# A change to a kernel

A Trainium2 kernel in raw Bass. Each change is traced through the code before it is run; then its result is given, and at the end why.

## The inputs

From the reference program:

~~~python
D_MODEL = 1024
BATCH = 1
SEQ = 1024
DEPTH = 2
N_MIXERS = 2
N_LRU_LAYERS = (DEPTH + 1) // 2
N_SB_LAYERS = DEPTH // 2
LRU_HEADS = max(4, D_MODEL // 64)
LRU_BLOCK = max(16, (((4 * D_MODEL) // 3) // LRU_HEADS) // 16 * 16)
LRU_WIDTH = LRU_HEADS * LRU_BLOCK
LRU_C = 8.0
CONV_WIDTH = 4
SB_HEAD_DIM = 64
SB_HEADS = max(4, D_MODEL // SB_HEAD_DIM)
SB_WIDTH = SB_HEADS * SB_HEAD_DIM
Q_BLOCK = 128
RMS_EPS = 1e-6
kernel_name = "hybrid_rglru_stickbreaking_trunk"
_drawn_inputs = setup_inputs
def setup_inputs(seed: int = 0) -> dict:
    key = jax.random.key(seed)
    ks = jax.random.split(key, 12)
    f32 = jnp.float32
    x = jax.random.normal(ks[0], (BATCH, SEQ, D_MODEL), f32)
    norm_g = 1.0 + 0.02 * jax.random.normal(ks[1], (DEPTH, D_MODEL), f32)
    final_norm_g = 1.0 + 0.02 * jax.random.normal(ks[2], (D_MODEL,), f32)
    lru_w_in = jax.random.normal(ks[3], (N_LRU_LAYERS, D_MODEL, 2 * LRU_WIDTH), f32) * D_MODEL ** -0.5
    lru_conv_w = jax.random.normal(ks[4], (N_LRU_LAYERS, CONV_WIDTH, LRU_WIDTH), f32) * CONV_WIDTH ** -0.5
    lru_conv_b = 0.01 * jax.random.normal(ks[5], (N_LRU_LAYERS, LRU_WIDTH), f32)
    lru_w_gates = jax.random.normal(ks[6], (N_LRU_LAYERS, LRU_HEADS, LRU_BLOCK, 2 * LRU_BLOCK), f32) * LRU_BLOCK ** -0.5
    lru_b_gates = 0.01 * jax.random.normal(ks[7], (N_LRU_LAYERS, LRU_HEADS, 2 * LRU_BLOCK), f32)
    u = jax.random.uniform(ks[8], (N_LRU_LAYERS, LRU_WIDTH), f32, minval=0.9, maxval=0.999)
    a0 = u ** (1.0 / LRU_C)
    lru_lambda = jnp.log(a0) - jnp.log1p(-a0)
    lru_w_out = jax.random.normal(ks[9], (N_LRU_LAYERS, LRU_WIDTH, D_MODEL), f32) * LRU_WIDTH ** -0.5
    sb_w_in = jax.random.normal(ks[10], (N_SB_LAYERS, D_MODEL, 4 * SB_WIDTH), f32) * D_MODEL ** -0.5
    sb_w_out = jax.random.normal(ks[11], (N_SB_LAYERS, SB_WIDTH, D_MODEL), f32) * SB_WIDTH ** -0.5
    return {"x": x, "norm_g": norm_g, "final_norm_g": final_norm_g,
            "lru_w_in": lru_w_in, "lru_conv_w": lru_conv_w, "lru_conv_b": lru_conv_b,
            "lru_w_gates": lru_w_gates, "lru_b_gates": lru_b_gates, "lru_lambda": lru_lambda,
            "lru_w_out": lru_w_out, "sb_w_in": sb_w_in, "sb_w_out": sb_w_out}
def setup_inputs(seed=0):
    import zlib
    import numpy as np
    out = dict(_drawn_inputs(seed))
    spreads = {}
    factors = {'norm_g': 3.594, 'final_norm_g': 2.784, 'lru_b_gates': 8.0}
    for name, (base, spread) in spreads.items():
        noise = np.random.default_rng([zlib.crc32(name.encode()), seed]).standard_normal(out[name].shape)
        drawn = base * np.exp(spread * noise) if base else spread * noise
        out[name] = __import__('jax').numpy.asarray(drawn.astype(out[name].dtype))
    for name, factor in factors.items():
        out[name] = (out[name] * factor).astype(out[name].dtype)
    return out
~~~

## The kernel

This version passes the check below. Parts that the changes do not touch are left out, as marked.

~~~python
import concourse.bass as bass
from concourse import mybir
from contextlib import ExitStack
P = 128
T = 1024
D = 1024
KD = D // P
HALF = 512
LRU = 1280
LT = LRU // P
GRP = 5
EPS = 1e-6
N_IN = 2 * LT
N_GATE = N_IN + 2 * KD
PAIRS = 8
HD = 64
N_QKV = N_GATE + PAIRS
# ... lines 18 to 24 stand in the diff
PAR = 104
def build(nc, xT, params, weights, w_gate, kept, out):
    F32, F32R, BF16 = mybir.dt.float32, mybir.dt.float32r, mybir.dt.bfloat16
    ALU, ACT = mybir.AluOpType, mybir.ActivationFunctionType
    ctx = ExitStack()
    with ctx:
        def sb(name, shape, dt=F32):
            return ctx.enter_context(nc.sbuf_tensor(name, shape, dt))
        def sem(name):
            return ctx.enter_context(nc.semaphore(name))
        class Count:
            def __init__(self, name, credit=0):
                self.sem, self.credit = sem(name), credit
            def after(self, t):
                return self.sem, t + 1 + self.credit
        split = sb("split", [P, 22 * T], F32R)
        h_hi, h_lo = split[:, 0:KD * T], split[:, KD * T:2 * KD * T]
        xb_hi, xb_lo = split[:, 16 * T:19 * T], split[:, 19 * T:22 * T]
        rows = sb("rows", [P, LT * T])
        w_stage = sb("w_stage", [P, D])
        w_hi = sb("w_hi", [P, 2, D], F32R)
        w_lo = sb("w_lo", [P, 2, D], F32R)
        scale = sb("scale", [P, T])
        par = sb("par", [P, PAR])
        tiny = sb("tiny", [P, 7, LT])
        ones = sb("ones", [P, 1])
        eps = sb("eps", [P, 1])
        zero = sb("zero", [P, 1])
        ident = sb("ident", [P, P])
# ... lines 54 to 56 left out
        with ExitStack() as turn:
            def tb(name, shape, dt=F32):
                return turn.enter_context(nc.sbuf_tensor(name, shape, dt))
# ... lines 60 to 66 left out
        with ExitStack() as turn:
            q_pair = tb("q_pair", [P, 2, 2, T], F32R)
            v_pair = tb("v_pair", [P, 2, KD, 2, P], F32R)
            att = tb("att", [P, KD, 2, P], F32R)
            fail = tb("fail", [P, 2, T + 1])
            proj = tb("proj", [P, T])
            o_part = tb("o_part", [P, 2, P])
        with ExitStack() as turn:
            fin_sum = tb("fin_sum", [P, T])
            fin_sq = tb("fin_sq", [P, 2, T])
            fin_x = tb("fin_x", [P, 2, T])
            fin_out = tb("fin_out", [P, KD, T])
        k_pair = split[:, 16 * T:20 * T].rearrange("p (s h n) -> p s h n", s=2, h=2)
        k_low = split[:, 20 * T:22 * T].rearrange("p (s n) -> p s n", s=2)
        beta = rows[:, 8 * T:10 * T].rearrange("p (s n) -> p s n", s=2)
        sq_buf = {0: (gated[:, 2, :], gated), 1: (gated[:, 2, :], gated), 2: (fin_sum[:, :], fin_sq)}
        ps = [ctx.enter_context(nc.psum_tensor(f"ps{i}", [P, T], F32)) for i in range(4)]
        x_loaded = [sem(f"x_loaded{i}") for i in range(KD)]
        par_loaded, w_loaded, gw_loaded, x1_kept = sem("par_loaded"), sem("w_loaded"), sem("gw_loaded"), sem("x1_kept")
        xs_loaded = [sem("xs_loaded0"), sem("xs_loaded1")]
        x1_loaded = [sem("x1_loaded0"), sem("x1_loaded1")]
        stored = sem("stored")
        act_step, dve_step, pool_step, decay_ready, consts = (
            sem("act_step"), sem("dve_step"), sem("pool_step"), sem("decay_ready"), sem("consts"))
        w_hi_ready, w_lo_ready, w_used = Count("w_hi_ready"), Count("w_lo_ready"), Count("w_used", 2)
        gw_hi_ready, gw_lo_ready = Count("gw_hi_ready"), Count("gw_lo_ready", 1)
        sq_ready, sq_added = Count("sq_ready"), Count("sq_added")
        sums_done, root_done, rstd_ready, rstd_spread, scale_ready = (
            Count("sums_done"), Count("root_done"), Count("rstd_ready"), Count("rstd_spread"), Count("scale_ready"))
        hhi_ready, hlo_ready = Count("hhi_ready"), Count("hlo_ready")
        taps_ready, conv_done = Count("taps_ready", 1), Count("conv_done", 1)
        xbhi_ready, xblo_ready = Count("xbhi_ready"), Count("xblo_ready", 2)
        gated_done, gsig_done, gsilu_done = Count("gated_done", 1), Count("gsig_done"), Count("gsilu_done")
        ri_done, ri_sig, root_ready, lru_done = Count("ri_done", 2), Count("ri_sig", 1), Count("root_ready"), Count("lru_done", 2)
        yhi_act, ylo_pool, ylo_dve = Count("yhi_act"), Count("ylo_pool"), Count("ylo_dve")
        x1_done = Count("x1_done", 2)
        pg_done, bsig_done, silu_done = Count("pg_done", 2), Count("bsig_done"), Count("silu_done", 2)
# ... lines 104 to 110 stand in the diff
        ohi_ready, olo_ready = Count("ohi_ready"), Count("olo_ready")
        half_used, half_x2, half_sq, half_gain = Count("half_used"), Count("half_x2"), Count("half_sq"), Count("half_gain")
        x2_done, gain_done, fin_dve, fin_pool = Count("x2_done", 2), Count("gain_done"), Count("fin_dve"), Count("fin_pool")
        credited = [w_used, gw_lo_ready, taps_ready, conv_done, xblo_ready, gated_done, ri_done, ri_sig, lru_done,
                    x1_done, pg_done, silu_done, alo_done, av_done, o_done, x2_done]
        class Chain:
            def __init__(self, eng, s):
                self.eng, self.s, self.base, self.k = eng, s, 0, 0
            def __call__(self, ins):
                self.k += 1
                ins.then_inc(self.s, 1)
                self.eng.wait_ge(self.s, self.base + self.k)
            def enter(self, i, per):
                self.start, self.per = self.base + self.k, per
                self.base, self.k = self.start + i * per, 0
            def leave(self, trips):
                assert self.k == self.per, (self.k, self.per)
                self.base, self.k = self.start + trips * self.per, 0
        def at(t, n=T):
            return slice(t * n, t * n + n)
        def dram_tile(src, t):
            return src[bass.ds(t, 1)].rearrange("a p n -> p (a n)")
        def y_col(c):
            return (c * T, (KD + c) * T) if c < KD else ((8 + c) * T, (10 + c) * T)
        Y_POOL = range(GRP, LT - 1)
        def y_split(c):
            return ylo_pool.after(c - GRP) if c in Y_POOL else ylo_dve.after(c if c < GRP else GRP)
        PLAN, r = [], 0
        for u in range(UNITS):
# ... lines 140 to 160 stand in the diff
            def load_weights(n, width=D):
                sp.wait_ge(*w_lo_ready.after(n - 1))
                sp.dma_start(w_stage[:, 0:width], dram_tile(weights, n)[:, 0:width]).then_inc(w_loaded, 16)
            sp.dma_start(par[:, :], params).then_inc(par_loaded, 16)
            sp.dma_start(w_stage[:, :], weights[0]).then_inc(w_loaded, 16)
            for k in range(KD):
                sp.dma_start(rows[:, at(k)], xT[k]).then_inc(x_loaded[k], 16)
            load_weights(1)
            with sp.Fori(0, 2) as g:
                for j in range(GRP):
                    J = g * GRP + j
                    sp.wait_ge(*gw_lo_ready.after(J - 1))
                    sp.dma_start(gw_stage[:, :], dram_tile(w_gate, J)).then_inc(gw_loaded, 16)
                    for m in range(2):
                        load_weights(J * 2 + m + 2)
            def residual_load(dt, q):
                sp.wait_ge(*x1_done.after(dt - 2))
                sp.dma_start(work[:, q, :], dram_tile(xT, dt)).then_inc(xs_loaded[q], 16)
            for n in range(N_IN + 2, N_IN + 4):
                load_weights(n, GRP * P)
            sp.wait_ge(*lru_done.after(LT - 1))
            with sp.Fori(0, KD // 2 - 1) as i:
                for q in range(2):
                    dt = i * 2 + q
                    residual_load(dt, q)
                    for m in range(2):
                        load_weights(dt * 2 + m + N_IN + 4, GRP * P)
# ... lines 188 to 196 left out
            sp.wait_ge(*olo_ready.after(PAIRS - 1))
            def last_loads(dt, q, more):
                sp.wait_ge(*x2_done.after(dt - 2))
                sp.dma_start(fin_x[:, q, :], dram_tile(kept, dt)).then_inc(x1_loaded[q], 16)
                if more:
# ... lines 202 to 207 left out
            for half in range(2):
                for k in (0, 1, 3, 2):
                    sp.wait_ge(*(fin_pool.after(half) if k == 3 else fin_dve.after(3 * half + k)))
                    sp.dma_start(out[2 * k:2 * k + 2].rearrange("k p n -> p k n")[:, :, at(half, HALF)],
                                 fin_out[:, 2 * k:2 * k + 2, at(half, HALF)]).then_inc(stored, 16)
            sp.wait_ge(stored, 16 * KD)
        @block.gpsimd
        def _(pool):
# ... lines 216 to 222 left out
            link(nc.gpsimd.memset(ident[:, :], 0.0))
            nc.gpsimd.affine_select(out=ident[:, :], in_=ident[:, :], compare_op=ALU.not_equal, fill=1.0,
                                    base=0, pattern=[[-1, P]], channel_multiplier=1).then_inc(consts, 1)
            pool.wait_ge(consts, 5)
            nc.gpsimd.tensor_copy(ident_b[:, :], ident[:, :]).then_inc(consts, 1)
# ... lines 228 to 230 left out
            def low(dst, src, hi):
                return nc.gpsimd.tensor_tensor(dst, src, hi.bitcast(F32), ALU.subtract)
            def weight_lo(n, m, width=D):
                pool.wait_ge(*w_hi_ready.after(n))
                low(w_lo[:, m, 0:width], w_stage[:, 0:width], w_hi[:, m, 0:width]).then_inc(w_lo_ready.sem, 1)
# ... lines 236 to 242 left out
            for J in range(LT):
                weight_lo(J * 2 + 2, 0)
                pool.wait_ge(*xbhi_ready.after(J))
                low(xb_lo[:, at(J % 3)], conv[:, J % 3, :], xb_hi[:, at(J % 3)]).then_inc(xblo_ready.sem, 1)
                weight_lo(J * 2 + 3, 1)
                pool.wait_ge(*gw_hi_ready.after(J))
                low(gw_lo[:, :], gw_stage[:, :], gw_hi[:, :]).then_inc(gw_lo_ready.sem, 1)
                pool.wait_ge(*gsig_done.after(J))
                nc.gpsimd.tensor_tensor(gated[:, J % 3, :], gated[:, J % 3, :], rows[:, at(J)], ALU.mult).then_inc(gsilu_done.sem, 1)
            for c in Y_POOL:
                hi, lo = y_col(c)
                pool.wait_ge(*yhi_act.after(c))
                low(split[:, lo:lo + T], rows[:, at(c)], split[:, hi:hi + T]).then_inc(ylo_pool.sem, 1)
# ... lines 256 to 263 left out
            def silu(p, m):
                pool.wait_ge(*bsig_done.after(p))
                nc.gpsimd.tensor_tensor(rows[:, at(p) if isinstance(p, int) else bass.ts(p, T)],
                                        rows[:, at(p) if isinstance(p, int) else bass.ts(p, T)], beta[:, m, :],
# ... lines 268 to 272 left out
            with pool.Fori(1, PAIRS // 2) as i:
# ... lines 274 to 276 left out
            def k_lower(p, s, h):
                pool.wait_ge(*khi_done.after(p))
                own = slice(h * HD, h * HD + HD)
                low(k_low[own, s, :], proj[own, :], k_pair[own, s, h, :]).then_inc(klo_done.sem, 1)
                pool.wait_ge(*klo_done.after(2 * p + h))
            def weight_lo_half(n, m, half):
                if half == 0:
                    pool.wait_ge(*w_hi_ready.after(n))
                ins = low(w_lo[:, m, at(half, HALF)], w_stage[:, at(half, HALF)], w_hi[:, m, at(half, HALF)])
                if half == 1:
                    ins.then_inc(w_lo_ready.sem, 1)
            def attend(p, u):
                lo = left(u)
                pool.wait_ge(*scan_done.after(p * UNITS + u))
                nc.gpsimd.tensor_tensor(beta[:, u % 2, lo:T], beta[:, u % 2, lo:T], fail[:, u % 2, lo + 1:T + 1],
                                        ALU.mult).then_inc(att_done.sem, 1)
            def pair(i, s, more):
                p = i * 2 + s
                for e in range(1, UNITS + 1):
                    if e + 1 < UNITS:
                        attend(p, e + 1)
                    elif more:
                        attend(p + 1, e + 1 - UNITS)
                    if more and e in (K_AT + 3, K_AT + 4):
                        pool.wait_ge(*att_done.after(p * UNITS + e + 1))
                        k_lower(p + 1, 1 - s, e - K_AT - 3)
                    for half in range(2):
                        if more and e in W_LO_AT[half]:
                            c = 3 * s + W_LO_AT[half].index(e) + N_QKV + 5
                            weight_lo_half(i * 6 + c, c % 2, half)
            weight_lo(N_QKV + 2, 0)
            pool.wait_ge(*w_lo_ready.after(N_QKV + 2))
            k_lower(0, 0, 0)
            k_lower(0, 0, 1)
            weight_lo(N_QKV + 3, 1)
            attend(0, 0)
            weight_lo(N_QKV + 4, 0)
            attend(0, 1)
            with pool.Fori(0, PAIRS // 2 - 1) as i:
                for s in range(2):
                    pair(i, s, True)
            pair(PAIRS // 2 - 1, 0, True)
            pair(PAIRS // 2 - 1, 1, False)
# ... lines 320 to 322 left out
            for half in range(2):
                cols = at(half, HALF)
# ... lines 325 to 327 left out
                rms = scale[:, cols].rearrange("p (a n) -> p a n", a=1).to_broadcast([P, 2, HALF])
                nc.gpsimd.tensor_tensor(fin_out[:, KD - 2:KD, cols], x, rms, ALU.mult).then_inc(fin_pool.sem, 1)
        @block.scalar
        def _(act):
            link = Chain(act, act_step)
            def weight_hi(n, m, width=D):
                act.wait_ge(w_loaded, (n + 1) * 16)
                act.wait_ge(*w_used.after(n - 2))
                nc.scalar.copy(w_hi[:, m, 0:width], w_stage[:, 0:width]).then_inc(w_hi_ready.sem, 1)
# ... lines 337 to 347 left out
            def keep_scale(t):
                act.wait_ge(*rstd_spread.after(t))
                nc.scalar.copy(scale[:, :], ps[2][:, :]).then_inc(scale_ready.sem, 1)
# ... lines 351 to 362 left out
            def y_high(c):
# ... lines 364 to 366 left out
                nc.scalar.copy(split[:, hi:hi + T], rows[:, at(c)]).then_inc(yhi_act.sem, 1)
# ... lines 368 to 379 left out
            for J in range(LT):
# ... lines 381 to 384 left out
                nc.scalar.copy(xb_hi[:, at(J % 3)], conv[:, J % 3, :]).then_inc(xbhi_ready.sem, 1)
# ... lines 386 to 393 left out
                nc.scalar.copy(gw_hi[:, :], gw_stage[:, :]).then_inc(gw_hi_ready.sem, 1)
# ... lines 395 to 408 left out
            for i in range(KD // 2):
                n = N_IN + 4 * i + 2
                last = i == KD // 2 - 1
# ... lines 412 to 414 left out
                if last:
# ... lines 416 to 418 left out
                for q in range(2):
                    weight_hi(n + 2 + q, q, D if last else GRP * P)
# ... lines 421 to 423 left out
            for k in range(GRP, KD):
                h_high(k, PAR_G + KD)
            weight_hi(N_GATE + 2, 0)
            root(1)
            keep_scale(1)
            weight_hi(N_GATE + 3, 1)
            def gate_sigmoid(p, m):
                act.wait_ge(*pg_done.after(p))
                act.wait_ge(*silu_done.after(p - 2))
                nc.scalar.activation(beta[:, m, :], rows[:, at(p) if isinstance(p, int) else bass.ts(p, T)], ACT.Sigmoid).then_inc(bsig_done.sem, 1)
            gate_sigmoid(0, 0)
            gate_sigmoid(1, 1)
            with act.Fori(1, PAIRS // 2) as i:
                for m in range(2):
                    gate_sigmoid(i * 2 + m, m)
                    weight_hi(i * 2 + m + N_GATE + 2, m)
            def q_high(p, s):
                act.wait_ge(*proj_done.after(p * 3))
                for h in range(2):
                    own = slice(h * HD, h * HD + HD)
                    ins = nc.scalar.copy(q_pair[own, s, h, :], proj[own, :])
                ins.then_inc(qhi_done.sem, 1)
            def k_high(p, s):
                act.wait_ge(*proj_done.after(p * 3 + 1))
                for h in range(2):
                    own = slice(h * HD, h * HD + HD)
# ... lines 450 to 457 stand in the diff
                act.wait_ge(*z_ready.after(U))
# ... lines 459 to 465 stand in the diff
                h, bank = k // 4, k % 2
                act.wait_ge(*av_done.after(p * UNITS + 2 * k + 1))
                act.wait_ge(*o_done.after(p * KD + k - 1))
                nc.scalar.copy(o_part[h * HD:h * HD + HD, :, :],
                               ps[3][HD:P, at(bank, HALF)].rearrange("p (u x n) -> p u x n", u=2, x=2)[:, :, 0, :]).then_inc(opart_done.sem, 1)
# ... lines 471 to 491 stand in the diff
                        sigmoids(p + 1, e + 2 - UNITS)
                    if e % 2 == 0:
                        o_second(p, e // 2 - 1)
                    if more and e == Q_AT + 1:
                        q_high(p + 1, 1 - s)
                    if more and e == K_AT + 1:
                        k_high(p + 1, 1 - s)
                    if more and e in W_HI_AT:
                        c = 3 * s + W_HI_AT.index(e) + N_QKV + 5
                        weight_hi(i * 6 + c, c % 2)
                    if more and e == V_AT + 2:
                        v_high(p + 1, 1 - s)
                    if not more and e == 1:
                        act.wait_ge(*w_used.after(N_OUT2 - 1))
                    for c in range(PAIRS - 1):
                        if not more and e == SPLIT_AT[c]:
                            o_high(c)
            q_high(0, 0)
            weight_hi(N_QKV + 2, 0)
            k_high(0, 0)
            weight_hi(N_QKV + 3, 1)
            sigmoids(0, 0, False)
            weight_hi(N_QKV + 4, 0)
            sigmoids(0, 1, False)
            v_high(0, 0)
            att_high(0, 0, True)
            sigmoids(0, 2)
            with act.Fori(0, PAIRS // 2 - 1) as i:
                for s in range(2):
                    pair(i, s, True)
            pair(PAIRS // 2 - 1, 0, True)
            pair(PAIRS // 2 - 1, 1, False)
            o_high(PAIRS - 1)
# ... lines 525 to 531 left out
            for half in range(2):
                x2 = rows[:, (KD - 1) * T + half * HALF:(KD - 1) * T + half * HALF + HALF]
                act.wait_ge(*half_x2.after(half))
                nc.scalar.activation(fin_sq[:, 1, at(half, HALF)], x2, ACT.Square).then_inc(half_sq.sem, 1)
# ... lines 536 to 540 left out
                nc.scalar.copy(scale[:, at(half, HALF)], ps[2][:, at(half, HALF)]).then_inc(scale_ready.sem, 1)
        @block.vector
        def _(dve):
            link = Chain(dve, dve_step)
            def low(dst, src, hi):
                return nc.vector.tensor_tensor(dst, src, hi.bitcast(F32), ALU.subtract)
# ... lines 547 to 562 left out
            low(w_lo[:, 1, :], w_stage[:, :], w_hi[:, 1, :]).then_inc(w_lo_ready.sem, 1)
# ... lines 564 to 612 left out
            def y_low(c):
                dve.wait_ge(*yhi_act.after(c))
                hi, lo = y_col(c)
                low(split[:, lo:lo + T], rows[:, at(c)], split[:, hi:hi + T]).then_inc(ylo_dve.sem, 1)
# ... lines 617 to 623 left out
            for dt in range(KD):
                i, q = divmod(dt, 2)
# ... lines 626 to 631 left out
                if dt:
                    add_square(dt, 1)
            for k in range(GRP, KD):
                h_lower(k, PAR_G + KD, 1)
            invert(1)
            link(nc.vector.memset(fail[:, :, T:T + 1], 1.0))
            dve.wait_ge(x1_kept, 16 * KD)
            dve.wait_ge(*scale_ready.after(1))
            with dve.Fori(0, PAIRS // 2) as i:
                for m in range(2):
                    p = i * 2 + m
                    dve.wait_ge(*w_used.after(p + N_GATE))
                    nc.vector.tensor_tensor(rows[:, bass.ts(p, T)], ps[m][:, :], scale[:, :], ALU.mult).then_inc(pg_done.sem, 1)
            def scaled(n, bank=0):
                dve.wait_ge(*w_used.after(n))
                nc.vector.tensor_tensor(proj[:, :], ps[bank][:, :], scale[:, :], ALU.mult).then_inc(proj_done.sem, 1)
            def q_low(p, s):
                dve.wait_ge(*qhi_done.after(p))
                for h in range(2):
                    own, other = slice(h * HD, h * HD + HD), slice(HD - h * HD, 2 * HD - h * HD)
                    ins = low(q_pair[other, s, h, :], proj[own, :], q_pair[own, s, h, :])
                ins.then_inc(qlo_done.sem, 1)
            def k_double(p, s):
                dve.wait_ge(*khi_done.after(p))
                for h in range(2):
                    own, other = slice(h * HD, h * HD + HD), slice(HD - h * HD, 2 * HD - h * HD)
# ... lines 658 to 666 stand in the diff
                keys = fail[:, u % 2, lo:T][:, ::-1]
                nc.vector.tensor_tensor_scan(keys, keys, zero[:, :].to_broadcast([P, T - lo]), 1.0, ALU.mult, ALU.add).then_inc(scan_done.sem, 1)
            def o_lower(p):
                dve.wait_ge(*ohi_ready.after(p))
                low(h_lo[:, at(p)], rows[:, at(p)], h_hi[:, at(p)]).then_inc(olo_ready.sem, 1)
            def o_join(p, k):
                h, bank = k // 4, k % 2
                own = slice(h * HD, h * HD + HD)
                v_hi = ps[3][0:HD, at(bank, HALF)].rearrange("p (u x n) -> p u x n", u=2, x=2)
                part = o_part[own, :, :]
                dve.wait_ge(*opart_done.after(p * KD + k))
                link(nc.vector.tensor_tensor(part, v_hi[:, :, 1, :], part, ALU.add))
# ... lines 679 to 716 stand in the diff
                            o_lower(c)
            scaled(N_QKV)
            q_low(0, 0)
            dve.wait_ge(*qlo_done.after(0))
            scaled(N_QKV + 1, 1)
            k_double(0, 0)
            products(0, 0)
            dve.wait_ge(*klo_done.after(1))
            scaled(N_QKV + 2)
            products(0, 1)
            v_low(0, 0)
            att_low(0, 0)
            with dve.Fori(0, PAIRS // 2 - 1) as i:
                link.enter(i, 4 * KD)
                for s in range(2):
                    pair(i, s, True)
                link.leave(PAIRS // 2 - 1)
            pair(PAIRS // 2 - 1, 0, True)
            pair(PAIRS // 2 - 1, 1, False)
            o_lower(PAIRS - 1)
            dve.wait_ge(*olo_ready.after(PAIRS - 1))
            for dt in range(KD - 1):
                dve.wait_ge(*w_used.after(N_OUT2 + dt))
                dve.wait_ge(x1_loaded[dt % 2], 16 * (dt // 2 + 1))
                nc.vector.tensor_tensor(rows[:, at(dt)], ps[dt % 2][:, :], fin_x[:, dt % 2, :], ALU.add).then_inc(x2_done.sem, 1)
                if dt:
                    add_square(dt, 2)
            def last_x2(half):
                cols = at(half, HALF)
                dve.wait_ge(*half_used.after(half))
                dve.wait_ge(x1_loaded[1], 16 * (KD // 2))
                nc.vector.tensor_tensor(rows[:, (KD - 1) * T + half * HALF:(KD - 1) * T + half * HALF + HALF], ps[1][:, cols],
# ... lines 749 to 753 left out
            def finish(half, pairs):
                cols = at(half, HALF)
                dve.wait_ge(*scale_ready.after(2 + half))
                dve.wait_ge(*gain_done.after(KD - 2))
                for k in pairs:
                    x = rows[:, 2 * k * T:2 * k * T + 2 * T].rearrange("p (k n) -> p k n", k=2)[:, :, cols]
                    rms = scale[:, cols].rearrange("p (a n) -> p a n", a=1).to_broadcast([P, 2, HALF])
# ... lines 761 to 769 left out
        def _(pe):
# ... lines 771 to 776 left out
            def spread(t, blocks=range(KD)):
                pe.wait_ge(*rstd_ready.after(t))
                for k in blocks:
                    ins = nc.tensor.matmul(ps[2][:, at(k, P)], rstd[:, k:k + 1].to_broadcast([P, P]), ident[:, :],
                                           start=True, stop=True)
                ins.then_inc(rstd_spread.sem, 1)
            def tile_product(dst, wh, wl, hi, lo, first, last):
                for s in range(2):
                    cols = at(s, HALF)
                    nc.tensor.matmul(dst[:, cols], wh, split[:, hi + s * HALF:hi + s * HALF + HALF], start=first, stop=False)
                    nc.tensor.matmul(dst[:, cols], wh, split[:, lo + s * HALF:lo + s * HALF + HALF], start=False, stop=False)
                for s in range(2):
                    ins = nc.tensor.matmul(dst[:, at(s, HALF)], wl, split[:, hi + s * HALF:hi + s * HALF + HALF], start=False, stop=last)
                return ins
            def chunk(m, c, dst):
                return tile_product(dst, w_hi[:, m, at(c, P)], w_lo[:, m, at(c, P)], c * T, (KD + c) * T, c == 0, c == KD - 1)
            def project(n, m, dst, ready=None, midway=None):
                pe.wait_ge(*w_lo_ready.after(n))
                for c in range(KD):
# ... lines 796 to 799 left out
                    ins = chunk(m, c, dst)
# ... lines 801 to 826 left out
            for q in range(2):
                pe.wait_ge(*w_lo_ready.after(N_IN + q))
# ... lines 829 to 831 left out
                ins.then_inc(w_used.sem, 1)
            for q in range(2):
                pe.wait_ge(*w_lo_ready.after(N_IN + 2 + q))
                for c in range(GRP, LT - 1):
                    pe.wait_ge(*y_split(c))
                    y_chunk(q, c)
            pe.wait_ge(*y_split(LT - 1))
            for q in range(2):
                y_chunk(q, LT - 1).then_inc(w_used.sem, 1)
            with pe.Fori(1, KD // 2) as i:
                for m in range(2):
                    for q in range(2):
                        pe.wait_ge(*w_lo_ready.after(i * 4 + 2 * m + q + N_IN))
                        if m == 0:
                            pe.wait_ge(*x1_done.after(i * 2 + q - 2))
                        for c in range(m * GRP, m * GRP + GRP):
                            ins = y_chunk(q, c)
                        ins.then_inc(w_used.sem, 1)
            pe.wait_ge(*x1_done.after(KD - 2))
            project(N_GATE, 0, ps[0], lambda c: hlo_ready.after(KD + c))
            sums(1)
            pe.wait_ge(*x1_done.after(KD - 1))
            project(N_GATE + 1, 1, ps[1], midway={KD // 2: lambda: spread(1)})
            with pe.Fori(1, PAIRS // 2) as i:
                for m in range(2):
                    pe.wait_ge(*pg_done.after(i * 2 + m - 2))
# ... lines 858 to 874 stand in the diff
            def scores(p, s, u):
                h, b = PLAN[u][1:3]
                lo = T - (b + 1) * P
                own, blk = slice(h * HD, h * HD + HD), at(b, P)
                if u == 0:
                    pe.wait_ge(*qlo_done.after(p))
                    pe.wait_ge(*klo_done.after(2 * p + 1))
                    pe.wait_ge(*kdup_done.after(p))
                for a, e in ((max(lo, HALF), T), (lo, HALF)):
                    if a >= e:
                        continue
                    keys = slice(a - lo, e - lo)
                    nc.tensor.matmul(ps[1][:, a:e], q_pair[:, s, h, blk], k_pair[:, s, h, keys], start=True, stop=False)
                    ins = nc.tensor.matmul(ps[1][:, a:e], q_pair[own, s, h, blk], k_low[own, s, keys], start=False, stop=e < T)
# ... lines 889 to 922 stand in the diff
                    pe.wait_ge(*sig_done.after(p * UNITS + e + 1))
                    if e + 2 < UNITS:
                        scores(p, s, e + 2)
                    else:
                        scores(p + 1, 1 - s, e + 2 - UNITS)
            def pair(i, s, more):
# ... lines 929 to 942 stand in the diff
                        pe.wait_ge(*w_lo_ready.after(N_OUT2 + 1))
                        pe.wait_ge(*sig_done.after(p * UNITS + UNITS - 1))
# ... lines 945 to 951 stand in the diff
            project(N_QKV, 0, ps[0])
            pe.wait_ge(*pg_done.after(PAIRS - 1))
            project(N_QKV + 1, 1, ps[1])
            pe.wait_ge(*proj_done.after(0))
            project(N_QKV + 2, 0, ps[0], midway={KD - 1: lambda: scores(0, 0, 0)})
# ... lines 957 to 966 stand in the diff
                chunk(1, c, ps[1])
            pe.wait_ge(*olo_ready.after(PAIRS - 1))
            for m in range(2):
                chunk(m, KD - 1, ps[m]).then_inc(w_used.sem, 1)
            with pe.Fori(1, KD // 2 - 1) as i:
                for q in range(2):
                    pe.wait_ge(*x2_done.after(i * 2 + q - 2))
                    project(i * 2 + q + N_OUT2, q, ps[q])
            pe.wait_ge(*x2_done.after(KD - 4))
            project(N_ALL - 2, 0, ps[0])
            def half_sums(half):
                pe.wait_ge(*sq_added.after(3 * KD - 5))
                pe.wait_ge(*half_sq.after(half))
                for k in range(half * KD // 2, (half + 1) * KD // 2):
                    nc.tensor.matmul(ps[3][:, k:k + 1], fin_sum[:, at(k, P)], ones[:, :], start=True, stop=False)
                    ins = nc.tensor.matmul(ps[3][:, k:k + 1], fin_sq[:, 1, at(k, P)], ones[:, :], start=False, stop=True)
                ins.then_inc(sums_done.sem, 1)
            pe.wait_ge(*x2_done.after(KD - 3))
            pe.wait_ge(*w_lo_ready.after(N_ALL - 1))
            for half in range(2):
                cols = at(half, HALF)
                for c in range(KD):
                    if half == 1 and c == 3:
                        half_sums(0)
                    if half == 1 and c == 6:
                        spread(2, range(KD // 2))
                    m_hi = h_hi[:, c * T + half * HALF:c * T + half * HALF + HALF]
                    m_lo = h_lo[:, c * T + half * HALF:c * T + half * HALF + HALF]
# ... lines 995 to 1000 left out
def kernel(**inputs):
# ... lines 1002 to 1037 left out
    for name, v in host.items():
        v = np.ascontiguousarray(v)
        arrays[f"in_{name}"] = v
        args.append(nc.dram_tensor(f"in_{name}", v.shape, mybir.dt.from_np(v.dtype), kind="ExternalInput").ap())
    out = nc.dram_tensor("out_dram", (KD, P, T), mybir.dt.float32, kind="ExternalOutput").ap()
    kept = nc.dram_tensor("kept_x1", (KD, P, T), mybir.dt.float32, kind="Internal").ap()
# ... lines 1044 to 1046 left out
~~~

## The check

Each version is built for the chip and then run in the instruction-level simulator with its race detector on. The run must end, and the outputs must be finite and agree with the reference within bounds. A version can fail by a data race, a semaphore race, a deadlock, NaN or inf, wrong values, a read of memory that it has not written, or a refusal by the build. The simulator fills memory that was never written with NaN and refuses most reads of bytes that still belong to an earlier tile.

## Change 1, to the kernel above

~~~diff
--- before.py
+++ after.py
@@ -18,7 +18,8 @@
 N_OUT2 = N_QKV + 3 * PAIRS
 N_ALL = N_OUT2 + KD
 UNITS = 16
-ROUNDS = 24
+V_ROUNDS = 2
+ROUNDS = 24 + V_ROUNDS
 SCALE = HD ** -0.5
 MASKED = -1e30
 PAR_G, PAR_CW, PAR_CB, PAR_BR, PAR_BI, PAR_LAM, PAR_FG = 0, 16, 56, 66, 76, 86, 96
@@ -104,7 +105,6 @@
         proj_done = Count("proj_done")
         qhi_done, qlo_done = Count("qhi_done"), Count("qlo_done")
         khi_done, klo_done, kdup_done = Count("khi_done"), Count("klo_done"), Count("kdup_done")
-        vturn_done, vhi_done, vlo_done = Count("vturn_done"), Count("vhi_done"), Count("vlo_done")
         z_ready, sig_done, scan_done, att_done = Count("z_ready"), Count("sig_done"), Count("scan_done"), Count("att_done")
         turn_done, ahi_done, alo_done = Count("turn_done"), Count("ahi_done"), Count("alo_done", 2)
         av_done, opart_done, o_done = Count("av_done", 1), Count("opart_done"), Count("o_done", 2)
@@ -140,21 +140,29 @@
             h, b = divmod(u, KD)
             b = KD - 1 - b if h else b
             PLAN.append((u, h, b, r, b // 4 + 1))
-            r += b // 4 + 1
+            r += b // 4 + 1 + (V_ROUNDS if u == UNITS - 2 else 0)
         assert r == ROUNDS
         PLACE = [3, 4, 0, 4, 0, 0, 0, 0, 0, 0, 0, 0, 0, 4, 0, 2]
         EARLY = (14, 15, 0)
         for u in EARLY:
             mine, last = (set(range(PLACE[x], PLACE[x] + PLAN[x][2] + 1)) for x in (u, (u - 1) % UNITS))
             assert not mine & last and max(mine) < KD
-        FILL = [1, 2, 2, 1, 2, 2, 2, 2, 2, 2, 2, 2, 2, 0, 0, 0]
+        FILL = [1, 1, 2, 2, 1, 2, 2, 2, 2, 2, 2, 1, 1, 1, 1, 1]
         assert sum(FILL) == 3 * KD
-        Q_AT, K_AT, V_AT = 4, 8, 12
+        AHEAD = 13
+        FILLED = sum(FILL[AHEAD:])
+        Q_AT, K_AT, V_AT = 3, 7, 12
         W_HI_AT = (Q_AT + 1, K_AT + 1, V_AT + 1)
         W_LO_AT = (Q_AT + 1, K_AT + 1, V_AT + 2), (Q_AT + 2, K_AT + 2, V_AT + 3)
         SPLIT_AT, OUT_AT = (1, 1, 2, 2, 3, 3, 4), (2, 3, 5, 7, 9, 11, 12)
         def left(u):
             return T - (PLAN[u % UNITS][2] + 1) * P
+        def round_of(p, e, last=False):
+            return p * ROUNDS + V_ROUNDS + PLAN[e % UNITS][3] + e // UNITS * ROUNDS - (V_ROUNDS if last and e == UNITS - 1 else 0)
+        def v_round(p):
+            return (p - 1) * ROUNDS + V_ROUNDS + PLAN[UNITS - 2][3] + PLAN[UNITS - 2][4] if not isinstance(p, int) or p else 0
+        def v_bank(p, x):
+            return (PLAN[UNITS - 1][3] + x) % 2 if not isinstance(p, int) or p else x
         block = ctx.enter_context(nc.Block())
         @block.sync
         def _(sp):
@@ -450,8 +458,10 @@
                     ins = nc.scalar.copy(k_pair[own, s, h, :], proj[own, :])
                 ins.then_inc(khi_done.sem, 1)
             def v_high(p, s):
-                act.wait_ge(*vturn_done.after(p))
-                nc.scalar.copy(v_pair[:, s, :, :, 0:HD], ps[0][:, :].rearrange("p (k h d) -> p k h d", k=KD, h=2)).then_inc(vhi_done.sem, 1)
+                for x in range(V_ROUNDS):
+                    act.wait_ge(*turn_done.after(v_round(p) + x))
+                    nc.scalar.copy(v_pair[:, s, 4 * x:4 * x + 4, :, 0:HD], ps[2][:, at(v_bank(p, x), HALF)].rearrange(
+                        "p (k h d) -> p k h d", k=4, h=2)).then_inc(ahi_done.sem, 1)
             def sigmoids(p, u, free=True):
                 lo = left(u)
                 U = p * UNITS + u
@@ -459,7 +469,7 @@
                 if free:
                     prev = PLAN[(u - 2) % UNITS]
                     act.wait_ge(*att_done.after(U - 2))
-                    act.wait_ge(*turn_done.after(p * ROUNDS + (prev[3] + prev[4] - 1 - (ROUNDS if u < 2 else 0))))
+                    act.wait_ge(*turn_done.after(p * ROUNDS + V_ROUNDS + (prev[3] + prev[4] - 1 - (ROUNDS if u < 2 else 0))))
                 nc.scalar.activation(fail[:, u % 2, lo:T], ps[1][:, lo:T], ACT.Sigmoid, scale=-SCALE)
                 nc.scalar.activation(beta[:, u % 2, lo:T], ps[1][:, lo:T], ACT.Sigmoid, scale=SCALE).then_inc(sig_done.sem, 1)
             def o_second(p, k):
@@ -471,21 +481,20 @@
             def o_high(p):
                 act.wait_ge(*o_done.after(p * KD + KD - 1))
                 nc.scalar.copy(h_hi[:, at(p)], rows[:, at(p)]).then_inc(ohi_ready.sem, 1)
-            def att_high(p, e, first=False):
+            def att_high(p, e, first=False, last=False):
                 h, b, r, n = PLAN[e % UNITS][1:]
                 if not first:
                     act.wait_ge(*av_done.after(p * UNITS + e - (2 if e % UNITS in EARLY else 1)))
-                r += e // UNITS * ROUNDS
                 for x in range(n):
                     cnt, bank, place = min(4, b + 1 - 4 * x), (r + x) % 2, PLACE[e % UNITS] + 4 * x
-                    act.wait_ge(*turn_done.after(p * ROUNDS + r + x))
+                    act.wait_ge(*turn_done.after(round_of(p, e, last) + x))
                     nc.scalar.copy(att[:, place:place + cnt, 0, :],
                                    ps[2][:, bank * HALF:bank * HALF + cnt * P].rearrange("p (k n) -> p k n", k=cnt)).then_inc(ahi_done.sem, 1)
             def pair(i, s, more):
                 p = i * 2 + s
                 for e in range(1, UNITS + 1):
                     if e < UNITS or more:
-                        att_high(p, e)
+                        att_high(p, e, last=not more)
                     if e + 2 < UNITS:
                         sigmoids(p, e + 2)
                     elif more:
@@ -658,9 +667,10 @@
                     ins = nc.vector.tensor_copy(k_pair[other, s, h, :], k_pair[own, s, h, :].bitcast(F32))
                 ins.then_inc(kdup_done.sem, 1)
             def v_low(p, s):
-                dve.wait_ge(*vhi_done.after(p))
-                low(v_pair[:, s, :, :, HD:P], ps[0][:, :].rearrange("p (k h d) -> p k h d", k=KD, h=2),
-                    v_pair[:, s, :, :, 0:HD]).then_inc(vlo_done.sem, 1)
+                for x in range(V_ROUNDS):
+                    dve.wait_ge(*ahi_done.after(v_round(p) + x))
+                    low(v_pair[:, s, 4 * x:4 * x + 4, :, HD:P], ps[2][:, at(v_bank(p, x), HALF)].rearrange(
+                        "p (k h d) -> p k h d", k=4, h=2), v_pair[:, s, 4 * x:4 * x + 4, :, 0:HD]).then_inc(alo_done.sem, 1)
             def products(p, u):
                 lo = left(u)
                 dve.wait_ge(*sig_done.after(p * UNITS + u))
@@ -679,38 +689,38 @@
                 link(nc.vector.tensor_tensor(part, v_hi[:, :, 0, :], part, ALU.add))
                 dst = rows[own, bass.ds(p * T + min(PLAN[2 * k][2], PLAN[2 * k + 1][2]) * P, 2 * P)]
                 nc.vector.tensor_tensor(dst, dst, part.rearrange("p u n -> p (u n)"), ALU.mult).then_inc(o_done.sem, 1)
-            def att_low(p, e):
+            def att_low(p, e, last=False):
                 h, b, r, n = PLAN[e % UNITS][1:]
-                r += e // UNITS * ROUNDS
                 for x in range(n):
                     cnt, bank, place = min(4, b + 1 - 4 * x), (r + x) % 2, PLACE[e % UNITS] + 4 * x
-                    dve.wait_ge(*ahi_done.after(p * ROUNDS + r + x))
+                    dve.wait_ge(*ahi_done.after(round_of(p, e, last) + x))
                     low(att[:, place:place + cnt, 1, :],
                         ps[2][:, bank * HALF:bank * HALF + cnt * P].rearrange("p (k n) -> p k n", k=cnt),
                         att[:, place:place + cnt, 0, :]).then_inc(alo_done.sem, 1)
             def pair(i, s, more):
                 p = i * 2 + s
                 for e in range(1, UNITS + 1):
+                    if more and e == V_AT + 1:
+                        dve.wait_ge(*klo_done.after(2 * p + 3))
+                        scaled(i * 6 + 3 * s + 5 + N_QKV)
                     if e + 1 < UNITS:
                         products(p, e + 1)
                     elif more:
                         products(p + 1, e + 1 - UNITS)
                     if e < UNITS or more:
-                        att_low(p, e)
+                        att_low(p, e, last=not more)
                     if e % 2 == 0:
                         o_join(p, e // 2 - 1)
-                    if more and e in (Q_AT, K_AT, V_AT + 1):
-                        kind = (Q_AT, K_AT, V_AT + 1).index(e)
+                    if more and e in (Q_AT, K_AT):
+                        kind = (Q_AT, K_AT).index(e)
                         if kind == 1:
                             dve.wait_ge(*qlo_done.after(p + 1))
-                        if kind == 2:
-                            dve.wait_ge(*klo_done.after(2 * p + 3))
                         scaled(i * 6 + 3 * s + 3 + kind + N_QKV)
                     if more and e == Q_AT + 2:
                         q_low(p + 1, 1 - s)
                     if more and e == K_AT + 2:
                         k_double(p + 1, 1 - s)
-                    if more and e == V_AT + 3:
+                    if more and e == V_AT + 2:
                         v_low(p + 1, 1 - s)
                     for c in range(PAIRS - 1):
                         if not more and e == SPLIT_AT[c]:
@@ -858,17 +868,19 @@
                     project(i * 2 + m + N_GATE, m, ps[m])
             def turn_v(p):
                 pe.wait_ge(*proj_done.after(p * 3 + 2))
-                for k in range(KD):
-                    ins = nc.tensor.transpose(ps[0][:, at(k, P)], proj[:, at(k, P)], ident[:, :])
-                ins.then_inc(vturn_done.sem, 1)
+                for x in range(V_ROUNDS):
+                    pe.wait_ge(*alo_done.after(v_round(p) + x - 2))
+                    for y in range(4 * x, 4 * x + 4):
+                        ins = nc.tensor.transpose(ps[2][:, at(v_bank(p, x) * 4 + y % 4, P)], proj[:, at(y, P)], ident[:, :])
+                    ins.then_inc(turn_done.sem, 1)
             def fill(i, s, u):
                 p = i * 2 + s + 1
                 for x in range(sum(FILL[:u]), sum(FILL[:u + 1])):
-                    kind, ch = divmod(x, KD)
+                    kind, ch = divmod(x + FILLED, KD)
                     c = 3 * s + 3 + kind + N_QKV
                     if ch == 0:
                         pe.wait_ge(*w_lo_ready.after(i * 6 + c))
-                        pe.wait_ge(*(vlo_done.after(p - 1) if kind == 0 else proj_done.after(p * 3 + kind - 1)))
+                        pe.wait_ge(*proj_done.after(p * 3 + kind - 1))
                     ins = chunk(c % 2, ch, ps[0])
                     if ch == KD - 1:
                         ins.then_inc(w_used.sem, 1)
@@ -889,34 +901,32 @@
                     if e == T:
                         ins = nc.tensor.matmul(ps[1][:, T - P:T], ident_b[:, :], mask[:, :], start=False, stop=True)
                 ins.then_inc(z_ready.sem, 1)
-            def turn(p, u):
+            def turn(p, u, last=False):
                 h, b, r, n = PLAN[u][1:]
                 pe.wait_ge(*att_done.after(p * UNITS + u))
                 lo = left(u)
                 for x in range(n):
                     bank = (r + x) % 2
-                    pe.wait_ge(*alo_done.after(p * ROUNDS + r + x - 2))
+                    pe.wait_ge(*alo_done.after(round_of(p, u, last) + x - 2))
                     for y in range(4 * x, min(4 * x + 4, b + 1)):
                         ins = nc.tensor.transpose(ps[2][:, bank * HALF + (y % 4) * P:bank * HALF + (y % 4) * P + P],
                                                   beta[:, u % 2, lo + y * P:lo + y * P + P], ident[:, :])
                     ins.then_inc(turn_done.sem, 1)
-            def values(p, s, u):
+            def values(p, s, u, last=False):
                 h, b, r, n = PLAN[u][1:]
                 bank = (u // 2) % 2
                 if u % 2 == 0:
                     pe.wait_ge(*o_done.after(p * KD + u // 2 - 2))
-                if u == 0:
-                    pe.wait_ge(*vlo_done.after(p))
                 col = bank * HALF + (b % 2) * 2 * P
                 for x in range(n):
-                    pe.wait_ge(*alo_done.after(p * ROUNDS + r + x))
+                    pe.wait_ge(*alo_done.after(round_of(p, u, last) + x))
                     for y in range(4 * x, min(4 * x + 4, b + 1)):
                         ins = nc.tensor.matmul(ps[3][:, col:col + 2 * P], v_pair[:, s, y, h, :],
                                                att[:, PLACE[u] + y, :, :].rearrange("p x n -> p (x n)"), start=y == 0, stop=y == b)
                 ins.then_inc(av_done.sem, 1)
             def prepare(p, s, e, more):
                 if e < UNITS:
-                    turn(p, e)
+                    turn(p, e, not more)
                 elif more:
                     turn(p + 1, 0)
                 if e + 2 < UNITS or more:
@@ -929,14 +939,14 @@
                 p = i * 2 + s
                 for u in range(UNITS):
                     early = (u + 1) % UNITS in EARLY
-                    if more:
+                    if more and (u < AHEAD or more == "all"):
                         fill(i, s, u)
                     if more and u == V_AT + 2:
                         turn_v(p + 1)
                     if not more and u in OUT_AT:
                         if u == OUT_AT[0]:
                             pe.wait_ge(*w_lo_ready.after(N_OUT2))
-                            pe.wait_ge(*vlo_done.after(PAIRS - 1))
+                            pe.wait_ge(*proj_done.after(3 * PAIRS - 1))
                         pe.wait_ge(*olo_ready.after(OUT_AT.index(u)))
                         chunk(0, OUT_AT.index(u), ps[0])
                     if not more and u == UNITS - 1:
@@ -945,7 +955,7 @@
                         chunk(1, 0, ps[1])
                     if early:
                         prepare(p, s, u + 1, more)
-                    values(p, s, u)
+                    values(p, s, u, not more)
                     if not early:
                         prepare(p, s, u + 1, more)
             pe.wait_ge(*pg_done.after(PAIRS - 2))
@@ -957,10 +967,13 @@
             pe.wait_ge(*sig_done.after(0))
             scores(0, 0, 1)
             turn_v(0)
+            pe.wait_ge(*w_lo_ready.after(N_QKV + 3))
+            for c in range(FILLED):
+                chunk(1, c, ps[0])
             prepare(0, 0, 0, True)
             with pe.Fori(0, PAIRS // 2 - 1) as i:
                 for s in range(2):
-                    pair(i, s, True)
+                    pair(i, s, "all")
             pair(PAIRS // 2 - 1, 0, True)
             pair(PAIRS // 2 - 1, 1, False)
             for c in range(1, KD - 1):
~~~

### Trace

1. The hunks in order.
   - Constants: `V_ROUNDS = 2`, `ROUNDS` 24 to 26.
   - Semaphores `vturn_done`, `vhi_done`, `vlo_done` go.
   - The plan: a gap of two rounds after unit 14, a new `FILL`, `AHEAD`, `FILLED`, `Q_AT` 3, `K_AT` 7, and the helpers `round_of`, `v_round`, `v_bank`.
   - ACT: `v_high` reads `ps[2]` in two halves and counts on `ahi_done`; `sigmoids` and `att_high` get new round numbers.
   - DVE: `v_low` likewise on `alo_done`; the V `scaled` moves to the top of e=13, `v_low` to e=14.
   - PE: `turn_v` writes `ps[2]` and counts on `turn_done`; `fill` is shifted by `FILLED`; `turn`/`values` renumbered; prologue chunks into `ps[0]`.

2. Round numbers. n is 1 for units 0-3 and 12-15, 2 for 4-11. r is 0,1,2,3,4,6,8,10,12,14,16,18,20,21,22, then 23+2=25 for unit 15, ending at 26, so `assert r == ROUNDS` holds. `round_of(0, 0)` is 2, unit 13 is 23, unit 14 is 24, `v_round(1)` is 25 and 26, unit 15 is 27, and `round_of(1, 0)` is 28. V of pair 0 takes 0 and 1. In pair 7 with `last`, unit 14 is 182+24 and unit 15 is 182+27-2=182+25. No number is skipped or doubled.

3. Do banks alternate with rounds? `v_bank` for p>0 gives (25+x)%2 = 1, 0. Unit 14 has bank 0 (r=22), V banks 1 and 0, unit 15 bank 1, next unit 0 bank 0. For p=0 V has 0, 1, then unit 0 has 0. In pair 7, unit 14 bank 0 is followed by unit 15 bank 1. Every round has the bank of its parity, so the `alo_done.after(round - 2)` waits guard the right bank.

4. Each counter assumes issue in round order. PE: `turn(p,14)` in `prepare` at u=13 (early), `turn_v(p+1)` at u=14, then `prepare(15)`, then `turn(p+1,0)` at u=15. ACT: `att_high(p,14)` at e=14, `v_high` at the end of e=14, `att_high(p,15)` at e=15. DVE: `att_low(p,14)`, then `v_low` under `e == V_AT + 2`, then `att_low(p,15)`. The prologue has V first on all three. Each of the three counters is raised by one engine in its loop, besides the two start credits of `alo_done`, so a reached count names one round.

5. The shifted fill. Running sums of `FILL`: 1,2,4,6,7,9,11,13,15,17,19,20,21,22,23,24; `FILLED` is 3. With x+3: Q ends at x=4 (u=3), K at x=12 (u=7), V at x=20 (u=12). x=21..23 at u=13..15 are kind 3, chunks 0-2 of the next Q. The prologue supplies these three for pair 0 with `chunk(1, c, ps[0])`; weight N_QKV+3=47 is odd, slot 1, matching `c % 2`. Kind 3 of s=0 has c=50, slot 0; next s=1 kind 0 has c=3+3+44=50. For s=1, c=53 at i equals 47+6 at i+1. The last "all" trip (i=2, s=1) opens N_QKV+21, which `pair(3, 0, True)` continues from chunk 3; that pair stops at `AHEAD`.

6. Are weights there in time? ACT writes index 0,1,2 of `W_HI_AT` = 4, 8, 13; with base=N_QKV+3s these are base+5,+6,+7. Their `w_used.after(n - 2)` names base+3 (u=3), base+4 (u=7), base+5 (u=12). Lows come at 4/5, 8/9, 14/15. Kind 2 starts at x=13, u=8, after base+5; kind 3 at u=13 needs base+6, ready after e=9; K at u=3 of the next pair needs the former base+7. Overwriting slot of base+6 by n=base+8 waits for that Q to finish. No cycle.

7. Could PE at u=13 block on `proj_done.after(p*3+2)`? DVE raises it at the top of e=13, needing `klo_done` (pool e=10 and 11) and `w_used` of u=12. DVE's e=12 needs sigmoid 13, turn 12 and o_part 5, all from PE work before u=13. At u=3, chunk x=5 waits for the Q scaling at DVE e=3, whose `att_low(p,3)` needs `turn(p,3)` from u=2. At u=8, K scaling at e=7 is likewise reachable. These waits close.

8. `turn_v` at u=14. x=0 waits for round 23 (unit 13), x=1 for round 24 (unit 14). `att_high(p,14)` waits `av_done` of unit 12, since 14 is in `EARLY`. ACT e=14 then runs `sigmoids(p+1,0)`, whose scores were issued at u=13, and `o_second(p,6)`, which needs values(13), issued before u=14. Then `v_high` runs; DVE's `o_join(6)` is fed and `v_low` follows. `turn(p,15)` waits round 25, `turn(p+1,0)` round 26. All advance.

9. Is `proj` still safe? The Q scaling of the next pair overwrites it at e=3, waiting for `w_used` of a matmul issued after the V transposes; the Trainium skill's TensorE page says matmuls complete in program order. K scaling waits `qlo_done`, which follows `qhi_done`. V scaling waits both `klo_done` counts.

10. `values` loses its `vlo_done` wait. For unit 0 it waits `alo_done` at round 28 for p=1, past V's 25 and 26; DVE raised those after `ahi_done`, so both halves of `v_pair` are written. The slot's former reader, `values(p-1, ., 15)`, precedes `turn_v(p+1)` on PE, and `v_high` waits for that `turn_done`.

11. `ps[0]` loses its guard too: Q chunks formerly waited for V reads there. V no longer lands there; chunk 0 waits for V's `proj_done`, and `turn_v(0)` has already waited for `proj_done.after(2)` in the prologue. Pair 7's output chunks wait `proj_done.after(23)`. Does `ps[2]` still hold the spread scale? DVE waits `scale_ready.after(1)` before any projection scaling, hence before `turn_v(0)`.

12. `sigmoids` release: for u=1, p*26+2+25+1-1-26 = p*26+1, which is the prior pair's unit 15 (27). For u=0 it is the prior unit 14. For u=2, p*26+2. All match.

13. Operands: each `v_high` half is [128, 4, 2, 64] against 512 fp32, one bank, at `at(v_bank, HALF)`; the transposes write bank*4 + y%4 blocks of 128, the same 512 columns. ACT and DVE may read PSUM. DVE takes one PSUM input and one SBUF input. The one-bank limit and the single-PSUM-input rule in the Trainium skill's PSUM page are met. `link.enter(i, 4 * KD)` still fits 2 links × 8 × 2 = 32.

14. Prologue: `turn_v(0)` waits `alo_done.after(-2)` = 1, met by the credit of 2. w_lo of N_QKV+3 comes from the pool before `attend(0,0)`, and ACT's copy precedes `sigmoids(0,0)`. `prepare(0,0,0)` waits round 0 of `alo_done`, from `v_low`. Nothing circular. Whether left-out lines still name a removed semaphore is not visible; no printed line does.

15. Weighing: no fault was found. The riskiest new access is the V transpose into the `ps[2]` banks shared with the attention turns, closed by `pe.wait_ge(*alo_done.after(v_round(p) + x - 2))` together with matching round order on the three engines. The forecast is a pass.

Verdict before the run: it passes the check (chance of passing: 90 in 100).

### Result

The version passed the check.

## Why change 1 passed

A near version failed with a data race:

~~~text
PsumBankConflict: PSUM bank conflict (core 0): PE WRITE(ps2) and the earlier Activation READ(ps2) both use PSUM bank 4, partitions 0-31, and nothing orders them: the earlier instruction is Activation instruction #195 and engine PE is only synchronized with Activation instructions through #194.
Prior Instruction I-1408 : ACT TensorCopy wait:S[turn_done]>=2 out=[dt.float32r@v_pair_set+1024:[[4096, 128], [128, 8], [1, 64]]] in=[dt.float32@ps2_set:[[1024, 128], [1, 512]]]  update:S[ahi_done]++1
[cut]
~~~

From that version to this one:

~~~diff
--- before.py
+++ after.py
@@ -162,4 +162,6 @@
         def v_round(p):
             return (p - 1) * ROUNDS + V_ROUNDS + PLAN[UNITS - 2][3] + PLAN[UNITS - 2][4] if not isinstance(p, int) or p else 0
+        def v_bank(p, x):
+            return (PLAN[UNITS - 1][3] + x) % 2 if not isinstance(p, int) or p else x
         block = ctx.enter_context(nc.Block())
         @block.sync
@@ -459,5 +461,5 @@
                 for x in range(V_ROUNDS):
                     act.wait_ge(*turn_done.after(v_round(p) + x))
-                    nc.scalar.copy(v_pair[:, s, 4 * x:4 * x + 4, :, 0:HD], ps[2][:, at((PLAN[UNITS - 1][3] + x) % 2, HALF)].rearrange(
+                    nc.scalar.copy(v_pair[:, s, 4 * x:4 * x + 4, :, 0:HD], ps[2][:, at(v_bank(p, x), HALF)].rearrange(
                         "p (k h d) -> p k h d", k=4, h=2)).then_inc(ahi_done.sem, 1)
             def sigmoids(p, u, free=True):
@@ -668,5 +670,5 @@
                 for x in range(V_ROUNDS):
                     dve.wait_ge(*ahi_done.after(v_round(p) + x))
-                    low(v_pair[:, s, 4 * x:4 * x + 4, :, HD:P], ps[2][:, at((PLAN[UNITS - 1][3] + x) % 2, HALF)].rearrange(
+                    low(v_pair[:, s, 4 * x:4 * x + 4, :, HD:P], ps[2][:, at(v_bank(p, x), HALF)].rearrange(
                         "p (k h d) -> p k h d", k=4, h=2), v_pair[:, s, 4 * x:4 * x + 4, :, 0:HD]).then_inc(alo_done.sem, 1)
             def products(p, u):
@@ -870,5 +872,5 @@
                     pe.wait_ge(*alo_done.after(v_round(p) + x - 2))
                     for y in range(4 * x, 4 * x + 4):
-                        ins = nc.tensor.transpose(ps[2][:, at((PLAN[UNITS - 1][3] + x) % 2 * 4 + y % 4, P)], proj[:, at(y, P)], ident[:, :])
+                        ins = nc.tensor.transpose(ps[2][:, at(v_bank(p, x) * 4 + y % 4, P)], proj[:, at(y, P)], ident[:, :])
                     ins.then_inc(turn_done.sem, 1)
             def fill(i, s, u):
~~~

The easiest place to break is the start of pair 0. The rule is in the code: `turn` waits only for `alo_done` two rounds back, so consecutive rounds must alternate halves of `ps[2]`, each taking the half of its round's parity. V of pair 0 takes rounds 0 and 1, and unit 0 takes round 2 in bank 0. `v_bank` returns `x` for p=0, so V takes 0 then 1, and the wait on round 0 covers the last reader of bank 0. For later pairs V's rounds 25 and 26 (p=1) fit `(PLAN[UNITS - 1][3] + x) % 2`, which gives 1, 0.

The near version used that expression for every pair. In pair 0 it put round 0 in bank 1 and round 1 in bank 0. Its message shows the Activation copy of round 1: `wait:S[turn_done]>=2`, output `v_pair_set+1024` (4·2·128, so x=1), input at the start of `ps2_set`. PE is synchronized only through #194, likely the x=0 copy, and the read is #195. The PE write is likely unit 0's transpose in `turn`, whose wait on round 0 says nothing of round 1. The Trainium skill's PSUM page also forbids two engines in one bank and quadrant at once.

On a chip. No chip run of this version is shown, and a pass in the simulator leaves that open.

The trace in hindsight. The forecast was right. Step 3 decided it: "For p=0 V has 0, 1, then unit 0 has 0" is exactly where the near version failed, and step 2's round numbers support it on recount. Step 15's closing line, the `alo_done` wait, stands in the near version too; it suffices only with the parity that step 3 checked. Step 14 left open whether omitted lines name a removed semaphore; the pass settles that for the build. The pass also agrees with the deadlock tracing in steps 6 to 8, in the simulator.

To carry over. When extra rounds join a two-bank rotation guarded by a wait two rounds back, check the bank of every round against its number's parity, and check the prologue apart from the steady loop.
